# A change to a kernel

A Trainium2 kernel in raw Bass. Each change is traced through the code before it is run; then its result is given, and at the end why.

## The inputs

From the reference program:

~~~python
D_MODEL = 1024
BATCH = 1
SEQ = 512
DEPTH = 1
CHUNK = 64
Q_BLOCK = 128
MEM_LEN = 256
MIX_WIDTH = D_MODEL
FOX_WIDTH = MIX_WIDTH // 2
FOX_HEAD_DIM = 64
FOX_HEADS = FOX_WIDTH // FOX_HEAD_DIM
GLA_WIDTH = MIX_WIDTH - FOX_WIDTH
GLA_HEADS = 4
GLA_VALUE_DIM = GLA_WIDTH // GLA_HEADS
GLA_KEY_DIM = GLA_VALUE_DIM // 2
GLA_KEY_WIDTH = GLA_HEADS * GLA_KEY_DIM
GLA_GATE_RANK = 16
GLA_TAU = 16.0
XATTN_HEADS = 4
XATTN_HEAD_DIM = D_MODEL // XATTN_HEADS
D_FF = 4 * D_MODEL
EPS = 1e-6
IN_SIZES = (FOX_WIDTH, FOX_WIDTH, FOX_WIDTH, FOX_HEADS,
            GLA_KEY_WIDTH, GLA_KEY_WIDTH, GLA_WIDTH, GLA_GATE_RANK, GLA_WIDTH)
IN_WIDTH = sum(IN_SIZES)
HEAD_DIM = 64
DA_HEADS = 8
DA_V_DIM = 2 * HEAD_DIM
NSA_HEADS = 16
NSA_GROUPS = 2
NSA_HPG = NSA_HEADS // NSA_GROUPS
CMP_BLOCK = 32
CMP_STRIDE = 16
CMP_HIDDEN = 256
SLC_BLOCK = 64
SLC_TOPN = 16
WIN = 512
SLC_Q_BLOCK = 64
D_FF_2 = 2816
ROPE_THETA = 10000.0
NEG_INF = -1e30
FORCE_SCORE = 1e9
NSA_GATE_W = 3 * NSA_HEADS
def setup_inputs(seed=0):
    out = dict(first_inputs(seed))
    for name, value in second_inputs(seed + 1).items():
        if name != "x":
            out[name + "_2"] = value
    return out
def setup_inputs(seed=0):
    import zlib
    import numpy as np
    out = dict(_drawn_inputs(seed))
    spreads = {}
    factors = {'norm_mix_g': 2.891,
     'fox_b_f': 3.05,
     'fox_q_norm_g': 8.0,
     'fox_k_norm_g': 8.0,
     'gla_b_gate': 8.0,
     'gla_out_norm_g': 6.88,
     'norm_xattn_g': 8.0,
     'norm_mem_g': 8.0,
     'xattn_q_norm_g': 8.0,
     'xattn_k_norm_g': 8.0,
     'norm_mlp_g': 3.374,
     'ffn1_norm_2': 4.391,
     'mix_norm_2': 3.837,
     'da_head_norm_2': 35.056,
     'cmp_pos_2': 24.956,
     'ffn2_norm_2': 13.514}
    for name, (base, spread) in spreads.items():
        noise = np.random.default_rng([zlib.crc32(name.encode()), seed]).standard_normal(out[name].shape)
        drawn = base * np.exp(spread * noise) if base else spread * noise
        out[name] = __import__('jax').numpy.asarray(drawn.astype(out[name].dtype))
    for name, factor in factors.items():
        out[name] = (out[name] * factor).astype(out[name].dtype)
    return out
~~~

## The kernel

This version passes the check below. Parts that the changes do not touch are left out, as marked.

~~~python
from contextlib import ExitStack
import numpy as np
import concourse.bass as bass
from concourse import mybir
ALU = mybir.AluOpType
ACT = mybir.ActivationFunctionType
F32 = mybir.dt.float32
F32R = mybir.dt.float32r
AX = mybir.AxisListType
PART = 128
T, M, D = 512, 256, 1024
KT = D // PART
PC = 256
QT = T // PART
HALF = 64
D_FF, D_FF2 = 4096, 2816
CMP_L, CMP_S = 32, 16
NCMP = (T - CMP_L) // CMP_S + 1
EPS = 1e-6
NEG = -1e30
BIG = 3e38
LAM_INIT = 0.8 - 0.6
FOX, GLA_KW, GLA_VW = 512, 256, 512
# ... lines 24 to 31 left out
P0, at = {}, 0
# ... lines 33 to 36 left out
    P0[name_] = at
    at += count_
PANELS = at
# ... lines 40 to 46 left out
NROWS = at
CAUSAL_GROUPS = []
# ... lines 49 to 52 left out
NG, NG_XA, NG_NS = len(CAUSAL_GROUPS), 4, 2 + 2 * len(CAUSAL_GROUPS)
CKEY = 32
UINIT = 8
# ... lines 56 to 59 left out
FINIT = 4
# ... lines 61 to 66 left out
NORM = {"mix": 0, "mem": 1, "xattn": 2, "mlp": 3, "ffn1": 4, "mix2": 5, "ffn2": 6, "final": 7}
def constants():
    p = np.arange(PART)
    parts, where, at = [], {}, 0
    def put(name, a):
        nonlocal at
        a = np.asarray(a, np.float32).reshape(PART, -1)
        where[name] = at
        at += a.shape[1]
        parts.append(a)
# ... lines 77 to 87 left out
    put("chunk", np.tile(np.arange(T)[None, :] % HALF != 0, (PART, 1)))
# ... lines 89 to 107 left out
CONSTS, CAT = constants()
N_ROW_LOADS = len(ROWS) + 2
def build(nc, d, out):
    ctx = ExitStack()
    with ctx:
        def sb(name, shape, dt=F32):
            return ctx.enter_context(nc.sbuf_tensor(name, shape, dt))
        def sem(name):
            return ctx.enter_context(nc.semaphore(name))
# ... lines 117 to 122 left out
        wh = sb("wh", [PART, 2, KT, PC], F32R)
        wl = sb("wl", [PART, 2, KT, PC], F32R)
        cst = sb("cst", [PART, CONSTS.shape[1]])
# ... lines 126 to 136 left out
        AW = 16512
        arena = sb("arena", [PART, AW])
        class Arena:
            def __init__(self, at=0):
                self.at = at
            def __call__(self, *shape):
                n = int(np.prod(shape))
                assert self.at + n <= AW, (self.at, n)
                v = arena[:, self.at:self.at + n]
                self.at += n
                if len(shape) == 2:
                    v = v.rearrange("p (a b) -> p a b", a=shape[0])
                elif len(shape) == 3:
                    v = v.rearrange("p (a b c) -> p a b c", a=shape[0], b=shape[1])
                return v
        memT = arena[:, AW - KT * M:].rearrange("p (k t) -> p k t", k=KT)
        def bank(name):
            return ctx.enter_context(nc.psum_tensor(name, [PART, 512], F32))
        pl = [bank("lin0"), bank("lin1")]
        ps = [bank("score0"), bank("score1")]
        pt = [bank("turned0"), bank("turned1")]
        po = [bank("mix0"), bank("mix1")]
        def c_(name, n, rows=PART):
            return cst[0:rows, CAT[name]:CAT[name] + n]
        ident = c_("ident", PART)
        ones = c_("ones", PART)
        eps = c_("eps", 1)
        def gcol(name, k):
            return gT[:, ROWS[name] + k:ROWS[name] + k + 1]
# ... lines 166 to 168 left out
        lin_done = sem("lin_done")
        lin_freed = [sem("lin_freed0"), sem("lin_freed1")]
# ... lines 171 to 185 left out
        cb_f, cb_hi, cb_lo, cb_o, cb_k = (sem("cb_" + n) for n in ("f", "hi", "lo", "o", "k"))
        kd = sem("kd")
        vt_t, vt_c = sem("vt_t"), sem("vt_c")
# ... lines 189 to 192 left out
        A = Arena()
        x_in, mem_in, rows_in, lp_in = A(QT, D), A(M // PART, D), A(PART), A(4, HALF)
        A = Arena()
# ... lines 196 to 199 left out
        A = Arena()
        SM, PB, PTs = A(2, T), A(2, T), A(2, T)
        att_end = A.at
        A = Arena(att_end)
# ... lines 204 to 208 left out
        H_sq, H_std, H_rs = SM, PB, PTs
        assert A.at <= AW - KT * M
        A = Arena()
        G_z, G_e = A(2, T), A(2, T)
        G_b = A(2, T)
        G_dec = A(2, T // HALF)
        G_qk, G_ke, G_v, G_r = A(4, T), A(2, T), A(QT, GLA_VW), A(4, T)
        G_qs, G_ks, G_es, G_vs = A(2, PART), A(2, PART), A(2, PART), A(GLA_VW)
        G_kn, G_at, G_S = A(2, PART), A(2, 2, HALF), A(2, PART)
        G_O = arena[:, 0:QT * GLA_VW].rearrange("p (t n) -> p t n", t=QT)
        assert A.at <= AW - KT * M
        G_lr = [x[0:16, KT - 1, :] for x in (ah, al)]
        A = Arena(att_end)
        C_on, C_q = A(2, QT, M), A(4, T)
        C_Q, C_K = A(KT, T), A(KT, M)
        assert A.at <= AW - KT * M
        C_V = A(2, D)
        C_rs = PTs
        C_sq, C_std = C_on[:, 0].rearrange("p a b -> p (a b)").rearrange("p (a b) -> p a b", a=2), C_q
        A = Arena(N_end)
        E_t, E_u = A(2, T), A(2, T)
        A = Arena(att_end)
        D_on, D_q, D_k = A(2, QT, PART), A(4, T), A(2, T)
        D_raw, D_t = A(4, T), A(2, T)
        D_V, D_g = A(QT, PC), A(2, T)
        A = Arena(att_end)
        S_on, S_qr, S_q = A(2, QT, PART), A(2, T), A(4, T)
        S_mg = A(KT, T)
        S_kd = A(2, 2, T)
        S_v = A(2, QT, PART)
        S_gate = A(QT, 48)
        S_gs = A(QT, 12)
        S_kc, S_vc = A(2, 2 * CKEY), A(2, 4, HALF)
        S_w2k, S_w2v = A(2, PART), A(2, HALF)
        S_h1 = A(2, 2, 2 * NCMP)
        S_gT = A(T)
        S_vT = S_on.rearrange("p a t n -> p a (t n)")
        assert A.at <= AW, A.at
        S_sg = PB
        S_x2 = S_q
        S_bf = SM
        S_kr = PTs
        S_kraw = PB
        B_h, B_l = ([x[:, 2 * a:2 * a + 2, :].rearrange("p a b -> p (a b)")[:, 0:16 * 2 * NCMP].rearrange("p (j g n) -> p j g n", j=16, g=2)
                     for a in range(2)] for x in (ah, al))
        def tiles(w):
            return w.rearrange("(q p) n -> p q n", p=PART)
        w_in, w_in2 = tiles(d["w_in"]), tiles(d["w_in_2"][0])
        w_out, w_out2 = tiles(d["w_out"]), tiles(d["w_out_2"][0])
        xwq, xwkv, xwo = tiles(d["xattn_wq"]), tiles(d["xattn_wkv"]), tiles(d["xattn_wo"])
        mw1, mw2 = tiles(d["mlp_w1"]), tiles(d["mlp_w2"])
        ffw = {n: tuple(tiles(d[f"{n}_{w}_2"][0]) for w in ("w1", "w3", "w2")) for n in ("ffn1", "ffn2")}
        wda, wns = tiles(d["w_proj_da_2"][0]), tiles(d["w_proj_nsa_2"][0])
        cw1 = [tiles(d["cmp_w1_2"][0, a]) for a in range(2)]
        block = ctx.enter_context(nc.Block())
        @block.sync
        def _(sp):
            sp.dma_start(cst[:], d["consts"]).then_inc(ld_const, 16)
            sp.dma_start(x_in, d["x"][0].rearrange("(t p) n -> p t n", p=PART)).then_inc(ld_x, 16)
            n_rows = 0
            for name, r in ROWS.items():
                v = d[name]
                if name in ("fox_q_norm_g", "fox_k_norm_g"):
                    for a in range(2):
                        sp.dma_start(rows_in[r:r + 1, a * HALF:(a + 1) * HALF], v.rearrange("(a n) -> a n", a=1)).then_inc(ld_rows, 16)
                        n_rows += 1
                    continue
                if name == "cmp_pos_2":
                    v = v[0].rearrange("v (j b) e -> (v j) (b e)", b=2)
                elif name == "da_head_norm_2":
                    v = v[0]
                elif len(v.shape) == 2:
                    v = v[0].rearrange("(k p) -> k p", p=PART)
# ... lines 282 to 290 left out
            def load(p, s, src):
                if not (isinstance(p, int) and p < 2):
                    sp.wait_ge(conv_done, p - 1)
                    sp.sem_inc(go_sp, 1)
                sp.dma_start(raw[:, s, 0:src.shape[1], 0:src.shape[2]], src).then_inc(raw_in[s], 16)
            def run(p0, n, w, col, rows=KT):
                if n <= 2:
                    for j in range(n):
                        load(p0 + j, (p0 + j) % 2, w[:, 0:rows, col + j * PC:col + (j + 1) * PC])
                    return
                with sp.Fori(0, n // 2) as i:
                    for j in range(2):
                        load(i * 2 + (p0 + j), (p0 + j) % 2, w[:, 0:rows, bass.ds(i * (2 * PC) + (col + j * PC), PC)])
# ... lines 304 to 343 left out
            def alternate(p0, wa, ca, wb):
                with sp.Fori(0, 4) as i:
                    load(i * 2 + p0, p0 % 2, wa[:, :, bass.ds(i * PC + ca, PC)])
                    load(i * 2 + (p0 + 1), (p0 + 1) % 2, wb[:, :, bass.ds(i * PC, PC)])
# ... lines 348 to 368 left out
        def _(pool):
# ... lines 370 to 372 left out
            def cut(p, s):
                pool.wait_ge(raw_in[s], landed(p, s))
                if not (isinstance(p, int) and p < 2):
                    pool.wait_ge(lin_done, p * 2 - 2)
                nc.gpsimd.tensor_tensor(wh[:, s], raw[:, s], one, ALU.mult).then_inc(hi_done, 1)
                pool.wait_ge(hi_done, p + 1)
                nc.gpsimd.tensor_tensor(wl[:, s], raw[:, s], wh[:, s].bitcast(F32), ALU.subtract).then_inc(conv_done, 1)
            def landed(p, s):
                if isinstance(p, int):
                    return 16 * (p // 2 + 1 + (s == small % 2 and p >= small))
                return p * 8 + (16 + 16 * (s == small % 2) - 8 * s)
# ... lines 384 to 393 left out
        def _(pe):
# ... lines 395 to 398 left out
            pe.sem_inc(gl_i, 2)
            def product(o, w, x, first, last):
                nc.tensor.matmul(o, w[0], x[0], start=first, stop=False)
                nc.tensor.matmul(o, w[0], x[1], start=False, stop=False)
                return nc.tensor.matmul(o, w[1], x[0], start=False, stop=last)
            def begin(p, c):
                if not (isinstance(p, int) and p == 0):
                    pe.wait_ge(lin_freed[c], p)
            def panel_t(p, s, act, n=T, kt=KT, m=PART, each=None, paired=False):
                pe.wait_ge(conv_done, p + 1)
                if paired:
                    begin(p, 0)
                    begin(p, 1)
                    for k in range(kt):
                        each(k)
                        for c in range(2):
                            cols = slice(c * PART, (c + 1) * PART)
                            mm = product(pl[c][:, 0:n], (wh[:, s, k, cols], wl[:, s, k, cols]), (act[0][:, k, 0:n], act[1][:, k, 0:n]), k == 0, k == kt - 1)
                            if k == kt - 1:
                                mm.then_inc(lin_done, 1)
                    return
                for c in range(2):
                    begin(p, c)
                    mc = m if isinstance(m, int) else m[c]
                    for k in range(kt):
# ... lines 424 to 426 left out
                        mm = product(pl[c][0:mc, 0:n], (wh[:, s, k, cols], wl[:, s, k, cols]),
                                     (act[0][:, k, 0:n], act[1][:, k, 0:n]), k == 0, k == kt - 1)
                    mm.then_inc(lin_done, 1)
            def panel_n(p, s, act, cols=(0, PC), tiles_=((0, 1), (2, 3)), only=None, between=None):
                pe.wait_ge(conv_done, p + 1)
                for c in range(2) if only is None else (only,):
# ... lines 433 to 436 left out
                    for j, t in enumerate(tiles_[c]):
                        for k in range(KT):
                            tok = slice(t * PART, (t + 1) * PART)
                            mm = product(pl[c][:, j * n:(j + 1) * n], (act[0][:, k, tok], act[1][:, k, tok]),
                                         (wh[:, s, k, cols[0]:cols[1]], wl[:, s, k, cols[0]:cols[1]]), k == 0, k == KT - 1)
                    mm.then_inc(lin_done, 1)
            X, Y = (xh, xl), (ah, al)
            def normed(call):
                return lambda k: pe.wait_ge(nm_lo, 8 * NORM[call] + k + 1)
            def mean(call, n=T):
                pe.wait_ge(nm_ac, 7 * NORM[call] + 7)
                if NORM[call]:
                    pe.wait_ge(nm_std, NORM[call])
                nc.tensor.matmul(po[0][:, 0:n], ones, N_acc[:, 0:n], start=True, stop=True).then_inc(nm_mm, 1)
            def groups(U, gs):
                n = len(gs)
# ... lines 453 to 475 left out
            def width(g):
                return sum(u["nk"] for u in g)
            def causal_groups(q, k, v, dv):
                gs = []
                for group in CAUSAL_GROUPS:
                    g = []
                    for n, (pr, a, t, col) in enumerate(group):
                        nk = (t + 1) * PART
                        g.append(dict(qk=[(q(pr, a, slice(t * PART, nk)), k(pr, a, nk))], col=col, nk=nk,
                                      pv=[(n * dv, dv, [col + b * PART for b in range(t + 1)], [v(pr, a, b) for b in range(t + 1)])]))
                    gs.append(g)
                return gs
            def turn_back(F, src, at=0):
                f = at % 2
                pe.wait_ge(fin_read, F - 1)
                for t in range(QT):
                    mm = nc.tensor.transpose(pt[f][:, t * PART:(t + 1) * PART], src[:, t, :], ident)
                mm.then_inc(fin_t, 1)
            pe.wait_ge(ld_const, 16)
            pe.wait_ge(ld_rows, 16 * N_ROW_LOADS)
            nc.tensor.transpose(pt[0][:, 0:NROWS], rows_in[0:NROWS, :], cst[0:NROWS, CAT["ident"]:CAT["ident"] + NROWS]).then_inc(st_t, 1)
            pe.wait_ge(ld_x, 16)
            for g in range(1, 17):
# ... lines 499 to 508 left out
            def head_sums(j, tile_sq, lhs):
                if j >= 2:
                    pe.wait_ge(hn_std, j - 1)
                for a, sq in enumerate(tile_sq):
                    mm = nc.tensor.matmul(po[j % 2][:, 0:sq.shape[-1]], lhs, sq, start=(a == 0), stop=(a == len(tile_sq) - 1))
                mm.then_inc(hn_mm, 1)
            def fox_sums(p):
                for c in range(2):
                    pe.wait_ge(lin_freed[c], p + 1)
                    head_sums(2 * (p - P0["fqk"]) + c, [H_sq[:, c, :]], c_("block", PART))
# ... lines 519 to 528 left out
            pe.wait_ge(lam_s, 5)
            nc.tensor.matmul(ps[0][:, 0:1], cst[0:1, CAT["ones"]:CAT["ones"] + PART], lam[0:1, 2:3], start=True, stop=True).then_inc(lam_p, 1)
            pe.wait_ge(lam_d, 1)
            with pe.Fori(0, 2) as i:
# ... lines 533 to 535 left out
                U = i * NG + U0["fox"]
# ... lines 537 to 595 left out
            def pair_sums(p, j, n):
                for c in range(2):
                    pe.wait_ge(lin_freed[c], p + 1)
                head_sums(j, [C_sq[:, c, 0:n] for c in range(2)], ones)
# ... lines 600 to 620 left out
            with pe.Fori(0, 2) as i:
                pe.wait_ge(at_st, i + (A0["xa"] + 1))
                pe.wait_ge(fin_read, i * 4 + F0["xa"])
                U = i * NG_XA + U0["xa"]
# ... lines 625 to 659 left out
            def rotate(o, src):
                nc.tensor.matmul(o[:, :], c_("rot", PART), src, start=True, stop=True).then_inc(rp_t, 1)
            with pe.Fori(0, 2) as r:
                for e in range(2):
# ... lines 664 to 666 left out
                    U = it * NG + U0["da"]
# ... lines 668 to 676 left out
                    def rotate_keys():
                        for c in range(2):
                            pe.wait_ge(lin_freed[c], p + 2)
                            rotate(po[c], D_raw[:, 2 + c, :])
# ... lines 681 to 686 left out
                                            lambda pr, a, b: D_V[:, b, pr * PART:(pr + 1) * PART], PART))
                pe.wait_ge(fin_rs, it + 2)
                for pr in range(2):
                    turn_back(it * 2 + (F0["da"] + pr), D_on[:, pr], pr)
            def alternate(p0, outputs):
                with pe.Fori(0, 4) as i:
                    panel_t(i * 2 + p0, p0 % 2, X)
                    pe.wait_ge(fin_read, outputs)
                    panel_t(i * 2 + (p0 + 1), (p0 + 1) % 2, Y)
            alternate(P0["mda"], F0["ns"])
            p = P0["kv"]
            panel_t(p, p % 2, X)
            for br in range(2):
                panel_t(p + 1 + br, (p + 1 + br) % 2, X)
            q = p + 3
            pe.wait_ge(conv_done, q + 1)
            begin(q, 0)
            for k in range(KT):
                mm = product(pl[0][0:48, :], (wh[:, q % 2, k, 0:48], wl[:, q % 2, k, 0:48]), (xh[:, k, :], xl[:, k, :]), k == 0, k == KT - 1)
            mm.then_inc(lin_done, 2)
            for br in range(2):
                pe.wait_ge(lin_freed[1], p + 2 + br)
                for t in range(QT):
                    mm = nc.tensor.transpose(pt[br][:, t * PART:(t + 1) * PART], S_vT[:, br, t * PART:(t + 1) * PART], ident)
                mm.then_inc(vt_t, 1)
            for br in range(2):
                pe.wait_ge(lin_freed[0], p + 2 + br)
                rotate(po[br], S_kraw[:, br, :])
            pe.wait_ge(lin_freed[0], p + 4)
            for t in range(QT):
                mm = nc.tensor.transpose(ps[0][:, t * 48:(t + 1) * 48], S_gT[0:48, t * PART:(t + 1) * PART], cst[0:48, CAT["ident"]:CAT["ident"] + 48])
            mm.then_inc(vt_t, 1)
            for a in range(2):
                for part in range(2):
                    q = P0["cmp"] + 2 * a + part
                    pe.wait_ge(conv_done, q + 1)
                    for c in range(2):
                        if part == 0:
                            begin(q, c)
                        if part == 0 and c == 0:
                            pe.wait_ge(cb_lo, 2 * a + 2)
                        for k in range(KT):
                            j = part * KT + k
                            cols = slice(c * PART, (c + 1) * PART)
                            mm = product(pl[c][:, 0:2 * NCMP], (wh[:, q % 2, k, cols], wl[:, q % 2, k, cols]),
                                         (B_h[a][:, j].rearrange("p g n -> p (g n)"), B_l[a][:, j].rearrange("p g n -> p (g n)")), j == 0, j == 15)
                        mm.then_inc(lin_done, 1)
            for c in range(2):
                pe.wait_ge(lin_freed[c], P0["cmp"] + 4)
            pe.wait_ge(ld_late, 16 * 6)
            pe.wait_ge(kd, 2)
            for c in range(2):
                mm = nc.tensor.matmul(po[0][:, 0:2 * NCMP], S_w2k[:, c, :], S_h1[:, 0, c, :], start=(c == 0), stop=(c == 1))
            mm.then_inc(cb_o, 1)
            for g in range(2):
                for c in range(2):
                    mm = nc.tensor.matmul(po[1][0:NCMP, g * HALF:(g + 1) * HALF], S_h1[:, 1, c, g * NCMP:(g + 1) * NCMP], S_w2v[:, c, :],
                                          start=(c == 0), stop=(c == 1))
            mm.then_inc(cb_o, 1)
            pe.wait_ge(cb_k, 2)
            with pe.Fori(0, 2) as g:
                kv = bass.ds(g, 1)
                for e in range(2):
                    it = g * 2 + e
                    p = it + P0["nq"]
                    U = it * NG_NS + U0["ns"]
                    panel_t(p, (P0["nq"] + e) % 2, X)
                    if e:
                        pe.wait_ge(at_of, U)
                        for pr in range(2):
                            turn_back(it * 2 + (F0["ns"] - 2 + pr), S_on[:, pr], pr)
                    for c in range(2):
                        pe.wait_ge(lin_freed[c], p + 1)
                        rotate(po[c], S_qr[:, c, :])
                    pe.wait_ge(fin_read, it * 2 + F0["ns"])
                    pe.wait_ge(at_st, it + (A0["ns"] + 1))
                    gs = []
                    for pr in range(2):
                        gs.append([dict(qk=[(S_qr[:, pr, t * PART:(t + 1) * PART], S_kc[:, kv, :].rearrange("p a n -> p (a n)"))], col=t * 2 * CKEY, nk=2 * CKEY,
                                        pv=[(t // 2 * PC, PC, [t // 2 * PART], [S_vc[:, kv].rearrange("p a n d -> p (a n d)")])] if t % 2 else [])
                                   for t in range(QT)])
                    for br in range(2):
                        gs += causal_groups(lambda pr, a, tok: S_q[:, 2 * pr + a, tok], lambda pr, a, nk: S_kd[:, br, kv, 0:nk].rearrange("p a n -> p (a n)"),
                                            lambda pr, a, b: S_v[:, br, b, bass.ds(g * HALF, HALF)], HALF)
                    groups(U, gs)
# ... lines 772 to 788 left out
        def _(act):
# ... lines 790 to 792 left out
            act.sem_inc(ml_hi, 2)
            def tile(p, c):
                act.wait_ge(lin_done, p * 2 + (c + 1))
            def dyn(buf, e):
                return buf[:, bass.ds(e, 1), :].rearrange("p a n -> p (a n)")
            def evac(p, c, dst, func=ACT.Copy, rows=PART, n=T, **kw):
                tile(p, c)
                nc.scalar.activation(dst, pl[c][0:rows, 0:n], func, **kw).then_inc(lin_freed[c], 1)
            def squares(name, src, ready, n=T):
                call = NORM[name]
                for k in range(KT):
                    ready(k)
                    if k >= 2:
                        act.wait_ge(nm_ac, 7 * call + max(k - 2, 1))
                    elif call:
                        act.wait_ge(nm_ac, 7 * call)
                    nc.scalar.activation(N_sq[:, k % 2, 0:n], src[:, k, 0:n], ACT.Square).then_inc(nm_sq, 1)
            def mean(name, n=T):
                act.wait_ge(nm_mm, NORM[name] + 1)
                nc.scalar.activation(N_std[:, 0:n], po[0][:, 0:n], ACT.Sqrt, bias=eps, scale=1.0 / D).then_inc(nm_std, 1)
            def norm_high(name, dst, n=T, after=None, ks=range(KT)):
                if after:
                    act.wait_ge(lin_done, 2 * after)
                for k in ks:
                    act.wait_ge(nm_xn, 8 * NORM[name] + k + 1)
                    nc.scalar.activation(dst[:, k, 0:n], N_xn[:, k % 2, 0:n], ACT.Copy).then_inc(nm_hi, 1)
            def norm(name, ready, dst=xh):
                squares(name, h, ready)
                mean(name)
                if dst is not None:
                    norm_high(name, dst)
            def after(p0):
                return lambda k: act.wait_ge(lin_freed[k % 2], p0 + k // 2 + 1)
            def groups(U, gs):
                n = len(gs)
                for s in range(n + 2):
# ... lines 829 to 844 left out
                    if j >= 0:
# ... lines 846 to 848 left out
                        act.sem_inc(go_act, 1)
                        nc.scalar.activation(PTs[:, j % 2, 0:w], pt[j % 2][:, 0:w], ACT.Copy).then_inc(at_pt, 1)
            def causal_groups(at=0):
                gs = []
                for g in CAUSAL_GROUPS:
                    gs.append(([(t + 1) * PART for _, _, t, _ in g], -1.0, at))
                    at += len(g)
                return gs
            def finish(F, dst, at=0):
                act.wait_ge(fin_t, F + 1)
                act.sem_inc(go_act, 1)
                nc.scalar.activation(dst, pt[at % 2][:, :], ACT.Copy).then_inc(fin_hi, 1)
            act.wait_ge(st_t, 1)
            nc.scalar.activation(gT[:], pt[0][:, 0:NROWS], ACT.Copy).then_inc(st_c, 1)
            for g in range(1, 17):
                if g == 9:
# ... lines 865 to 867 left out
                dst, n = (h[:, g - 1, :], T) if g < 9 else (memT[:, g - 9, :], M)
                nc.scalar.activation(dst, pt[g % 2][:, 0:n], ACT.Copy).then_inc(st_c, 1)
            norm_high("mix", xh)
            act.wait_ge(lam_s, 2)
            nc.scalar.activation(lam[0:1, 0:2], lam[0:1, 0:2], ACT.Exp).then_inc(lam_s, 1)
            def root(j, std, n, width):
                act.wait_ge(hn_mm, j + 1)
                if j >= 2:
                    act.wait_ge(hn_rs, j - 1)
                nc.scalar.activation(std[:, j % 2, 0:n], po[j % 2][:, 0:n], ACT.Sqrt, bias=eps, scale=1.0 / width).then_inc(hn_std, 1)
# ... lines 878 to 880 left out
            tile(p, 1)
            nc.scalar.activation(G_lr[0], pl[1][0:16, :], ACT.Copy).then_inc(gl_hi, 1)
            act.wait_ge(lin_freed[0], p + 1)
            nc.scalar.activation(X_e[0:8, :], X_z[0:8, :], ACT.Abs).then_inc(ls_a, 1)
# ... lines 885 to 888 left out
            for p in range(P0["fqk"], P0["fv"] + 2):
                for c in range(2):
                    tile(p, c)
                    if p < P0["fv"]:
                        k = 2 * (p - P0["fqk"]) + c
                        nc.scalar.activation(X_qk[:, k, :], pl[c][:, :], ACT.Copy)
                        if k >= 2:
                            act.wait_ge(hn_mm, k - 1)
                        nc.scalar.activation(H_sq[:, c, :], pl[c][:, :], ACT.Square).then_inc(lin_freed[c], 1)
                    else:
                        j = p - P0["fv"]
                        nc.scalar.activation(X_v[:, 2 * c:2 * c + 2, j * PC:(j + 1) * PC], pl[c][:, :].rearrange("p (a n) -> p a n", a=2),
                                             ACT.Copy).then_inc(lin_freed[c], 1)
                if P0["fqk"] < p <= P0["fv"]:
                    for c in range(2):
# ... lines 904 to 936 left out
            for j in range(2):
                for c in range(2):
                    p = P0["gv"] + j
                    tile(p, c)
                    nc.scalar.activation(G_v[:, 2 * c:2 * c + 2, j * PC:(j + 1) * PC], pl[c][:, :].rearrange("p (a n) -> p a n", a=2),
                                         ACT.Copy).then_inc(lin_freed[c], 1)
            for j in range(2):
                for c in range(2):
                    evac(P0["gr"] + j, c, G_r[:, 2 * j + c, :], ACT.Silu)
            with act.Fori(0, QT) as i:
                act.wait_ge(gl_i, i * 2 + 2)
                act.sem_inc(go_act, 1)
                nc.scalar.activation(G_vs, dyn(G_v, i), ACT.Copy).then_inc(gl_v, 1)
                act.wait_ge(gl_i, i * 2 + 4)
                act.sem_inc(go_act, 1)
# ... lines 952 to 962 left out
            for hd in range(4):
                act.wait_ge(fin_g, hd + 1)
                nc.scalar.activation(ah[:, 4 + hd, :], G_r[:, hd, :], ACT.Copy).then_inc(fin_hi, 1)
            squares("mem", memT, lambda k: act.wait_ge(fin_read, F0["gla"] + 4), n=M)
            mean("mem", M)
# ... lines 968 to 970 left out
            def evac_pair(p, j, dst, n):
                for c in range(2):
                    tile(p, c)
                    nc.scalar.activation(dst[:, 2 * (j % 4) + c, :], pl[c][:, 0:n], ACT.Copy)
                    if j > 8:
                        act.wait_ge(hn_mm, j)
                    nc.scalar.activation(C_sq[:, c, 0:n], pl[c][:, 0:n], ACT.Square).then_inc(lin_freed[c], 1)
            for j in range(4):
                evac_pair(P0["xk"] + j, 8 + j, C_K, M)
# ... lines 980 to 999 left out
            with act.Fori(0, D_FF // D) as r:
                for j in range(4):
                    for c in range(2):
# ... lines 1003 to 1006 left out
                        act.sem_inc(go_act, 1)
                        nc.scalar.activation(E_t[:, c, :], pl[c][:, :], ACT.Relu).then_inc(lin_freed[c], 1)
                        act.wait_ge(ml_u, m + 1)
                        nc.scalar.activation(ah[:, k, :], E_u[:, c, :], ACT.Copy).then_inc(ml_hi, 1)
            def gated(p, m, j):
                for c in range(2):
                    act.wait_ge(lin_freed[c], p)
                    tile(p, c)
                    act.sem_inc(go_act, 1)
                    nc.scalar.activation(E_t[:, c, :], pl[c][:, :], ACT.Silu).then_inc(lin_freed[c], 1)
                for c in range(2):
                    act.wait_ge(lin_freed[c], p + 2)
                    act.sem_inc(go_act, 1)
                    nc.scalar.activation(ah[:, 2 * j + c, :], E_u[:, c, :], ACT.Copy).then_inc(ml_hi, 1)
            def ffn(name, before):
                norm(name, after(before))
                p0, m0 = P0[name], MLP0[name]
                with act.Fori(0, 2) as r:
                    for j in range(4):
                        gated(r * 12 + (p0 + 2 * j), None, j)
                for j in range(3):
                    gated(p0 + 24 + 2 * j, None, j)
            ffn("ffn1", P0["mlp"] + 28)
            norm("mix2", after(P0["ffn1"] + 30))
            def da_parts(it):
                for pr in range(2):
                    act.wait_ge(fin_g, it * 2 + (4 + pr + 1))
                    act.sem_inc(go_act, 1)
                    nc.scalar.activation(dyn(ah, it * 2 + pr), D_g[:, pr, :], ACT.Copy).then_inc(fin_hi, 1)
            with act.Fori(0, 2) as r:
                for e in range(2):
# ... lines 1038 to 1047 left out
                    for c in range(2):
                        tile(p + 2, c)
                        act.sem_inc(go_act, 1)
                        nc.scalar.activation(D_V[:, 2 * c:2 * c + 2, :], pl[c][:, :].rearrange("p (a n) -> p a n", a=2), ACT.Copy).then_inc(lin_freed[c], 1)
                    groups(it * NG + U0["da"], causal_groups())
                    act.wait_ge(at_of, it * NG + (U0["da"] + NG))
# ... lines 1054 to 1056 left out
                            op = nc.scalar.activation(D_g[:, pr, t * PART:(t + 1) * PART], D_on[:, pr, t, :], ACT.Square,
                                                      accum_out=hss[:, QT * pr + t:QT * pr + t + 1])
                    op.then_inc(fin_ss, 1)
                    act.wait_ge(fin_ss, it + (1 + 1))
                    nc.scalar.activation(hstd[:, 0:8], hss[:, 0:8], ACT.Sqrt, bias=eps, scale=1.0 / PART).then_inc(fin_std, 1)
                da_parts(r * 2 + 1)
            def gates(p0):
                with act.Fori(0, 4) as i:
                    for c in range(2):
                        act.wait_ge(lin_freed[c], i * 2 + p0)
                        tile(i * 2 + p0, c)
                        act.sem_inc(go_act, 1)
                        nc.scalar.activation(S_sg[:, c, :], pl[c][:, :], ACT.Sigmoid).then_inc(lin_freed[c], 1)
            gates(P0["mda"])
            p = P0["kv"]
            for a in range(2):
                tile(p, a)
                for g in range(2):
                    r = slice(g * HALF, (g + 1) * HALF)
                    nc.scalar.activation(S_x2[0:HALF, 2 * a + g, :], pl[a][r, :], ACT.Copy)
                    op = nc.scalar.activation(S_x2[HALF:PART, 2 * a + g, 0:T - 1], pl[a][r, 1:T], ACT.Copy)
                op.then_inc(lin_freed[a], 1)
            for j in range(4):
                act.wait_ge(cb_f, j + 1)
                nc.scalar.activation(B_h[j // 2][:, :, j % 2, :], S_bf[:, j % 2, 0:16 * NCMP].rearrange("p (j n) -> p j n", j=16), ACT.Copy).then_inc(cb_hi, 1)
            for br in range(2):
                evac(p + 1 + br, 0, S_kraw[:, br, :])
                evac(p + 1 + br, 1, S_vT[:, br, :])
            evac(p + 3, 0, S_gT[0:48, :], ACT.Sigmoid, rows=48)
            for br in range(2):
                act.wait_ge(vt_t, br + 1)
                nc.scalar.activation(S_v[:, br].rearrange("p a n -> p (a n)"), pt[br][:, :], ACT.Copy).then_inc(vt_c, 1)
            act.sem_inc(lin_freed[1], 1)
            act.wait_ge(vt_t, 3)
            nc.scalar.activation(S_gate.rearrange("p a n -> p (a n)"), ps[0][:, 0:QT * 48], ACT.Copy).then_inc(vt_c, 1)
            for a in range(2):
                for c in range(2):
                    tile(P0["cmp"] + 2 * a + 1, c)
                    act.sem_inc(lin_freed[c], 1)
                    nc.scalar.activation(S_h1[:, a, c, :], pl[c][:, 0:2 * NCMP], ACT.Gelu_apprx_tanh).then_inc(lin_freed[c], 1)
            act.wait_ge(cb_o, 1)
            act.wait_ge(zero_s, 3)
            for a in range(2):
                half = slice(a * HALF, (a + 1) * HALF)
                op = nc.scalar.activation(S_kc[half, :, a * CKEY:a * CKEY + NCMP], po[0][half, 0:2 * NCMP].rearrange("p (g n) -> p g n", g=2), ACT.Copy)
            op.then_inc(cb_k, 1)
            act.wait_ge(cb_o, 2)
            for n in range(4):
                op = nc.scalar.activation(S_vc[n * CKEY:n * CKEY + NCMP, :, n, :], po[1][0:NCMP, 0:2 * HALF].rearrange("p (g n) -> p g n", g=2), ACT.Copy)
            op.then_inc(cb_k, 1)
            def ns_parts(it):
                for pr in range(2):
                    finish(it * 2 + (F0["ns"] + pr), dyn(ah, it * 2 + pr), pr)
            with act.Fori(0, 2) as g:
                for e in range(2):
                    it = g * 2 + e
                    act.wait_ge(at_s, it * NG_NS + U0["ns"])
                    act.wait_ge(at_st, it + A0["ns"])
                    for c in range(2):
                        evac(it + P0["nq"], c, S_qr[:, c, :])
                    if e:
                        ns_parts(g * 2)
                    groups(it * NG_NS + U0["ns"], [([QT * 2 * CKEY], float(HALF) ** -0.5, None)] * 2 + causal_groups(0) + causal_groups(16))
                ns_parts(g * 2 + 1)
            gates(P0["mnsa"])
            act.wait_ge(lin_done, 2 * P0["wout2"])
            for k in range(KT):
                act.wait_ge(mg_t, 2 + k + 1)
                nc.scalar.activation(ah[:, k, :], S_mg[:, k, :], ACT.Copy).then_inc(mg_hi, 1)
            ffn("ffn2", P0["wout2"])
            norm("final", after(P0["ffn2"] + 30), dst=None)
            for g in range(2 * QT):
                act.wait_ge(out_t, g + 1)
                nc.scalar.activation(O_nat[:, g // 2, (g % 2) * 512:(g % 2 + 1) * 512], pt[g % 2][:, :], ACT.Copy).then_inc(out_c, 1)
        @block.vector
        def _(dve):
# ... lines 1133 to 1141 left out
            def dyn(buf, e):
                return buf[:, bass.ds(e, 1), :].rearrange("p a n -> p (a n)")
            def tile(p, c):
                dve.wait_ge(lin_done, p * 2 + (c + 1))
            def low(dst, full, hi, done):
                nc.vector.tensor_tensor(dst, full, hi.bitcast(F32), ALU.subtract).then_inc(done, 1)
            def accumulate(name, k, n=T):
                call = NORM[name]
                dve.wait_ge(nm_sq, 8 * call + k + 1)
                if k == 1 and call:
                    dve.wait_ge(nm_rs, call)
                if k > 1:
                    dve.wait_ge(nm_ac, 7 * call + k - 1)
                nc.vector.tensor_tensor(N_acc[:, 0:n], N_sq[:, 0, 0:n] if k == 1 else N_acc[:, 0:n], N_sq[:, k % 2, 0:n], ALU.add).then_inc(nm_ac, 1)
# ... lines 1156 to 1169 left out
            def norm_root(name, n):
                dve.wait_ge(nm_std, NORM[name] + 1)
                if NORM[name]:
                    dve.wait_ge(nm_lo, 8 * NORM[name])
                nc.vector.reciprocal(N_rs[:, 0:n], N_std[:, 0:n]).then_inc(nm_rs, 1)
            def norm_low(call, k, n, dst):
                dve.wait_ge(nm_hi, 8 * call + k + 1)
                low(dst[1][:, k, 0:n], N_xn[:, k % 2, 0:n], dst[0][:, k, 0:n], nm_lo)
            def residual(p0, name, scale=1.0):
                for k in range(KT):
                    add(p0 + k // 2, k % 2, h[:, k, :], scale)
                    if name and k >= 2:
                        accumulate(name, k - 1)
                if name:
                    accumulate(name, KT - 1)
            def add(p, c, hk, scale):
                tile(p, c)
                if scale == 1.0:
                    nc.vector.tensor_tensor(hk, pl[c][:, :], hk, ALU.add).then_inc(lin_freed[c], 1)
                else:
                    nc.vector.scalar_tensor_tensor(hk, pl[c][:, :], scale, hk, ALU.mult, ALU.add).then_inc(lin_freed[c], 1)
            def groups(U, gs, out, coefs=None):
                n = len(gs)
                for s in range(n + 3):
# ... lines 1194 to 1208 left out
                    if 0 <= j < n:
                        if "cmp" in gs[j]:
                            dve.wait_ge(cs_s, gs[j]["cmp"] + 1)
                            dve.sem_inc(go_dve, 1)
                        lo, hi = gs[j]["at"]
# ... lines 1214 to 1220 left out
            def score_tiles(tiles_):
                def run(s):
                    for col, nk, mask, scale, at in tiles_:
                        op = nc.vector.tensor_tensor_reduce(out=SM[:, s % 2, col:col + nk], in0=ps[s % 2][:, col:col + nk], in1=mask, scale=scale,
                                                            scalar=BIG, op0=ALU.add, op1=ALU.min, accum_out=negm[:, at:at + 1])
                    op.then_inc(at_m, 1)
                return run
            def causal_groups(at=0):
                gs = []
                for g in CAUSAL_GROUPS:
                    gs.append(dict(scores=score_tiles([(col, (t + 1) * PART, causal[:, T - (t + 1) * PART:], -float(HALF) ** -0.5, at + m)
                                                       for m, (_, _, t, col) in enumerate(g)]), at=(at, at + len(g))))
                    at += len(g)
                return gs
            def finish(F, dst_h, dst_l, at=0):
                dve.wait_ge(fin_hi, F + 1)
                low(dst_l, pt[at % 2][:, :], dst_h, fin_read)
# ... lines 1238 to 1271 left out
            dve.wait_ge(lam_p, 1)
            nc.vector.tensor_copy(lam[:, 3:4], ps[0][:, 0:1]).then_inc(lam_d, 1)
            dve.wait_ge(hn_out, 8)
            with dve.Fori(0, 2) as i:
# ... lines 1276 to 1286 left out
                def out_fox(j):
                    for m, (pr, a, t, _) in enumerate(CAUSAL_GROUPS[j]):
                        at = gs[j]["at"][0] + m
                        op = nc.vector.tensor_scalar(X_on[:, pr, t, a * HALF:(a + 1) * HALF], po[j % 2][:, m * HALF:(m + 1) * HALF], rinv[:, at:at + 1], None, ALU.mult)
                    op.then_inc(at_of, 1)
# ... lines 1292 to 1381 left out
                def out_xa(j):
                    for m in range(2):
                        op = nc.vector.tensor_scalar(C_on[:, j // 2, 2 * (j % 2) + m, :], po[j % 2][:, m * M:(m + 1) * M], rinv[:, 2 * j + m:2 * j + m + 1], None, ALU.mult)
                    op.then_inc(at_of, 1)
# ... lines 1386 to 1390 left out
            def mlp(r):
                for j in range(4):
                    for c in range(2):
                        k = 2 * j + c
                        m = r * 8 + (MLP0["mlp"] + k)
                        dve.wait_ge(lin_freed[c], r * 8 + (P0["mlp"] + j + 1))
                        dve.wait_ge(ml_lo, m - 1)
                        dve.sem_inc(go_dve, 1)
                        nc.vector.tensor_tensor(E_u[:, c, :], E_t[:, c, :], E_t[:, c, :], ALU.mult).then_inc(ml_u, 1)
                        dve.wait_ge(ml_hi, m + 1)
                        low(al[:, k, :], E_u[:, c, :], ah[:, k, :], ml_lo)
# ... lines 1402 to 1406 left out
            def gated(p, m, j):
                for c in range(2):
                    dve.wait_ge(lin_freed[c], p + 1)
                    dve.wait_ge(ml_lo, m)
                    tile(p + 1, c)
                    dve.sem_inc(go_dve, 1)
                    nc.vector.tensor_tensor(E_u[:, c, :], pl[c][:, :], E_t[:, c, :], ALU.mult).then_inc(lin_freed[c], 1)
                for c in range(2):
                    dve.wait_ge(ml_hi, m + (c + 1))
                    low(al[:, 2 * j + c, :], E_u[:, c, :], ah[:, 2 * j + c, :], ml_lo)
            def ffn(name, gain, after):
                norm(name, gain)
                p0, m0 = P0[name], MLP0[name]
                with dve.Fori(0, 2) as r:
                    for j in range(4):
                        gated(r * 12 + (p0 + 2 * j), r * 8 + (m0 + 2 * j), j)
                    residual(r * 12 + (p0 + 8), None, 0.5)
                for j in range(3):
                    gated(p0 + 24 + 2 * j, m0 + 16 + 2 * j, j)
                residual(p0 + 30, after, 0.5)
# ... lines 1427 to 1430 left out
            def da_parts(it):
                for pr in range(2):
                    dve.wait_ge(fin_t, it * 2 + (F0["da"] + pr + 1))
                    dve.sem_inc(go_dve, 1)
                    gain = gT[:, bass.ds(it * 2 + (ROWS["da_head_norm_2"] + pr), 1)]
                    nc.vector.tensor_scalar(D_g[:, pr, :], pt[pr][:, :], gain, 1.0 - LAM_INIT, ALU.mult, ALU.mult).then_inc(fin_g, 1)
                for pr in range(2):
                    dve.wait_ge(fin_hi, it * 2 + (F0["da"] + pr + 1))
                    low(dyn(al, it * 2 + pr), D_g[:, pr, :], dyn(ah, it * 2 + pr), fin_read)
            def da_rope(it, which, src, rot, add):
                for c in range(2):
                    dve.wait_ge(rp_t, it * 4 + (R0["da"] + 2 * which + c + 1))
                    dve.sem_inc(go_dve, 1)
                    nc.vector.tensor_tensor(src[:, c, :], src[:, c, :], cos, ALU.mult)
                    nc.vector.tensor_tensor(D_t[:, c, :], rot[c][:, :], sin, ALU.mult).then_inc(rp_a, 1)
                for c in range(2):
                    dve.wait_ge(rp_a, it * 4 + (RA0["da"] + 2 * which + c + 1))
                    dve.sem_inc(go_dve, 1)
                    op = add(c)
                return op
            dve.wait_ge(zero_s, 1)
            with dve.Fori(0, 2) as r:
                for e in range(2):
# ... lines 1454 to 1456 left out
                    def add_q(c):
                        for a in range(2):
                            half = slice(a * HALF, (a + 1) * HALF)
                            op = nc.vector.tensor_tensor(D_q[half, 2 * c + a, :], D_raw[half, c, :], D_t[half, c, :], ALU.add)
                        return op
                    da_rope(it, 0, D_raw[:, 0:2], ps, add_q).then_inc(rp_b, 1)
                    dve.wait_ge(rp_b, it + 1)
                    da_rope(it, 1, D_raw[:, 2:4], po,
                            lambda c: nc.vector.tensor_tensor(D_k[:, c, :], D_raw[:, 2 + c, :], D_t[:, c, :], ALU.add)).then_inc(at_st, 1)
                    U = it * NG + U0["da"]
                    gs = causal_groups()
                    def coef_da(j):
                        if CAUSAL_GROUPS[j][0][1]:
                            lo, hi = gs[j]["at"]
                            nc.vector.tensor_scalar(coef[:, lo:hi], rinv[:, lo:hi], lam[:, 3:4], None, ALU.mult).then_inc(at_cf, 1)
# ... lines 1472 to 1493 left out
            def merge(p0, adds):
                with dve.Fori(0, 4) as i:
                    for c in range(2):
# ... lines 1497 to 1502 left out
                        dve.sem_inc(go_dve, 1)
                        nc.vector.tensor_tensor(SM[:, c, :] if adds else mg, pl[c][:, :], S_sg[:, c, :], ALU.mult).then_inc(lin_freed[c], 1)
                        if adds:
                            dve.wait_ge(lin_freed[c], p + 1)
# ... lines 1507 to 1548 left out
            def ns_parts(it):
                for pr in range(2):
                    finish(it * 2 + (F0["ns"] + pr), dyn(ah, it * 2 + pr), dyn(al, it * 2 + pr), pr)
            with dve.Fori(0, 2) as g:
                for e in range(2):
# ... lines 1554 to 1556 left out
                    U = it * NG_NS + U0["ns"]
# ... lines 1558 to 1571 left out
                    def cmp_scores(s):
                        w, n = QT * 2 * CKEY, it * 2 + s
                        sm = SM[:, s % 2, 0:w]
                        tiles_ = sm.rearrange("p (u k) -> p u k", k=CKEY)
                        top = negm[:, 32 + 8 * s:40 + 8 * s]
                        nc.vector.tensor_tensor(sm, ps[s % 2][:, 0:w], cmpm, ALU.add).then_inc(cs_a, 1)
                        dve.wait_ge(cs_a, n + 1)
                        dve.sem_inc(go_dve, 1)
                        nc.vector.tensor_reduce(top, tiles_, AX.X, ALU.max).then_inc(cs_m, 1)
                        dve.wait_ge(cs_m, n + 1)
                        dve.sem_inc(go_dve, 1)
                        nc.vector.tensor_tensor(tiles_, tiles_, top.unsqueeze(2).to_broadcast([PART, 2 * QT, CKEY]), ALU.subtract).then_inc(at_m, 1)
                    gs = [dict(scores=cmp_scores, cmp=it * 2 + pr, at=(32 + 8 * pr, 40 + 8 * pr), w=QT * 2 * CKEY) for pr in range(2)]
                    gs += causal_groups(0) + causal_groups(16)
                    def coef_ns(j):
                        lo, hi = gs[j]["at"]
                        if j < 2:
                            gate = S_gs[:, :, 6 * j:6 * j + 6:3]
                            op = nc.vector.tensor_tensor(coef[:, lo:hi].rearrange("p (t a) -> p t a", a=2), rinv[:, lo:hi].rearrange("p (t a) -> p t a", a=2), gate, ALU.mult)
                        else:
                            br = 1 + (j - 2) // NG
                            for m, (pr, a, t, _) in enumerate(CAUSAL_GROUPS[(j - 2) % NG]):
                                col = 6 * pr + 3 * a + br
                                op = nc.vector.tensor_tensor(coef[:, lo + m:lo + m + 1], rinv[:, lo + m:lo + m + 1], S_gs[:, t, col:col + 1], ALU.mult)
                        op.then_inc(at_cf, 1)
# ... lines 1597 to 1620 left out
_INS = ["x", "mem", "norm_mix_g", "w_in", "fox_b_f", "fox_q_norm_g", "fox_k_norm_g", "gla_w_gate2", "gla_b_gate", "gla_out_norm_g", "w_out",
# ... lines 1622 to 1624 left out
def kernel(**inputs):
# ... lines 1626 to 1629 left out
    for name in _INS + ["consts"]:
        a = CONSTS if name == "consts" else np.ascontiguousarray(inputs[name])
        arrays[f"in_{name}_dram"] = a
        d[name] = nc.dram_tensor(f"in_{name}_dram", a.shape, mybir.dt.from_np(a.dtype), kind="ExternalInput").ap()
    out = nc.dram_tensor("out_0_dram", (1, T, D), F32, kind="ExternalOutput").ap()
# ... lines 1635 to 1638 left out
~~~

## The check

Each version is built for the chip and then run in the instruction-level simulator with its race detector on. The run must end, and the outputs must be finite and agree with the reference within bounds. A version can fail by a data race, a semaphore race, a deadlock, NaN or inf, wrong values, a read of memory that it has not written, or a refusal by the build. The simulator fills memory that was never written with NaN and refuses most reads of bytes that still belong to an earlier tile.

## Change 1, to the kernel above

~~~diff
--- before.py
+++ after.py
@@ -242,6 +242,7 @@
         S_w2k, S_w2v = A(2, PART), A(2, HALF)
         S_h1 = A(2, 2, 2 * NCMP)
         S_gT = A(T)
+        S_hT = S_gT.rearrange("p (a n) -> p a n", a=2)
         S_vT = S_on.rearrange("p a t n -> p a (t n)")
         assert A.at <= AW, A.at
         S_sg = PB
@@ -720,19 +721,21 @@
                 for part in range(2):
                     q = P0["cmp"] + 2 * a + part
                     pe.wait_ge(conv_done, q + 1)
-                    for c in range(2):
-                        if part == 0:
-                            begin(q, c)
-                        if part == 0 and c == 0:
-                            pe.wait_ge(cb_lo, 2 * a + 2)
-                        for k in range(KT):
-                            j = part * KT + k
-                            cols = slice(c * PART, (c + 1) * PART)
-                            mm = product(pl[c][:, 0:2 * NCMP], (wh[:, q % 2, k, cols], wl[:, q % 2, k, cols]),
-                                         (B_h[a][:, j].rearrange("p g n -> p (g n)"), B_l[a][:, j].rearrange("p g n -> p (g n)")), j == 0, j == 15)
-                        mm.then_inc(lin_done, 1)
-            for c in range(2):
-                pe.wait_ge(lin_freed[c], P0["cmp"] + 4)
+                    if part == 0:
+                        begin(q, 0)
+                        pe.wait_ge(cb_lo, 2 * a + 2)
+                    for k in range(KT):
+                        j = part * KT + k
+                        mm = product(pl[0][0:2 * NCMP, 0:PC], tuple(x[a][:, j].rearrange("p g n -> p (g n)") for x in (B_h, B_l)),
+                                     (wh[:, q % 2, k, :], wl[:, q % 2, k, :]), j == 0, j == 15)
+                    mm.then_inc(lin_done, 2)
+            for a in range(2):
+                pe.wait_ge(lin_freed[0], P0["cmp"] + 2 * a + 2)
+                for c in range(2):
+                    mm = nc.tensor.transpose(ps[1][:, (2 * a + c) * 2 * NCMP:(2 * a + c + 1) * 2 * NCMP], S_hT[0:2 * NCMP, a, c * PART:(c + 1) * PART],
+                                             cst[0:2 * NCMP, CAT["ident"]:CAT["ident"] + 2 * NCMP])
+                mm.then_inc(vt_t, 1)
+            pe.wait_ge(vt_c, 3 + 2)
             pe.wait_ge(ld_late, 16 * 6)
             pe.wait_ge(kd, 2)
             for c in range(2):
@@ -1090,10 +1093,12 @@
             act.wait_ge(vt_t, 3)
             nc.scalar.activation(S_gate.rearrange("p a n -> p (a n)"), ps[0][:, 0:QT * 48], ACT.Copy).then_inc(vt_c, 1)
             for a in range(2):
-                for c in range(2):
-                    tile(P0["cmp"] + 2 * a + 1, c)
-                    act.sem_inc(lin_freed[c], 1)
-                    nc.scalar.activation(S_h1[:, a, c, :], pl[c][:, 0:2 * NCMP], ACT.Gelu_apprx_tanh).then_inc(lin_freed[c], 1)
+                act.wait_ge(lin_done, 2 * (P0["cmp"] + 2 * a + 2))
+                nc.scalar.activation(S_hT[0:2 * NCMP, a, :], pl[0][0:2 * NCMP, 0:PC], ACT.Gelu_apprx_tanh).then_inc(lin_freed[0], 2)
+                act.sem_inc(lin_freed[1], 2)
+            for a in range(2):
+                act.wait_ge(vt_t, 3 + a + 1)
+                nc.scalar.activation(S_h1[:, a].rearrange("p c n -> p (c n)"), ps[1][:, 4 * a * NCMP:4 * (a + 1) * NCMP], ACT.Copy).then_inc(vt_c, 1)
             act.wait_ge(cb_o, 1)
             act.wait_ge(zero_s, 3)
             for a in range(2):
~~~

### Trace

1. Hunks in order.
 - Layout: `S_hT` is a [128, 2, 256] view of `S_gT`, 512 fp32 columns of the arena. No new space is taken.
 - PE cmp section: the operand roles are swapped. Output goes to `pl[0][0:62, 0:256]` only, `lin_done` rises by 2 per panel, and `begin(q, 1)` is gone. Four transposes into `ps[1]` increment `vt_t`, and `vt_c >= 5` replaces two `lin_freed` waits.
 - ACT cmp section: Gelu goes from `pl[0]` to `S_hT` and raises `lin_freed[0]` by 2. A `sem_inc` raises `lin_freed[1]` by 2. Two copies from `ps[1]` to `S_h1` increment `vt_c`.

2. Shapes of the swapped product. NCMP = (512-32)//16+1 = 31, so 2*NCMP = 62. `B_h[a][:, j]` is [128, 2, 31], contiguous, and flattens to 62 stationary columns. The moving operand `wh[:, q % 2, k, :]` is [128, 256]. The output is 62 partitions by 256 fp32, 1 KiB, within one bank. `product` issues hi·hi, hi·lo and lo·hi with the new names in the w and x places, so the three terms are the same. j runs 0..7 in part 0 and 8..15 in part 1; `j == 0` starts and `j == 15` stops. Only one group is open in `pl[0]`, so no second start clears its bits. The result is the old one with rows and columns exchanged. The operands are of the same tensors as before and suit TensorE.

3. Does `lin_done` still count two per panel? Each (a, part) ends with `mm.then_inc(lin_done, 2)`. Cut's wait `p * 2 - 2` needs whole panels, so it still means that the earlier panel is consumed. ACT waits `2 * (P0["cmp"] + 2 * a + 2)`, which is reached only after part 1 of a. The increment is on the last matmul of the panel, and the Trainium skill's TensorE page states that matmuls complete in program order, so the count speaks for all 48 matmuls of that panel.

4. `lin_freed`. With p = P0["kv"], four panels precede cmp, so both counters stand at p+4 = cmp; `[1]` gets its fourth from `act.sem_inc(lin_freed[1], 1)`. At a=0, `begin(cmp, 0)` needs cmp and is met. Gelu a=0 takes `[0]` to cmp+2, and `begin(cmp+2, 0)` for a=1 needs exactly that, so the overwrite of `pl[0]` follows the read. Gelu a=1 gives cmp+4, and `[1]` gets 2+2. The printed index p+3 for the gate panel and the four cmp panels place nq at cmp+4, so `begin(P0["nq"], c)` is met on both. The `sem_inc` of `[1]` does not wait for an activation, but the last reader of `pl[1]` was the `S_vT` evacuation. PE already waited for it through `pe.wait_ge(lin_freed[1], p + 2 + br)`, and ACT waits on `vt_t` after that. The removed `begin(q, 1)` guarded a bank that cmp no longer writes.

5. `S_hT` over the gate bytes. `S_gT[0:48]` is read by the four transposes that bring `vt_t` to 3. ACT runs `act.wait_ge(vt_t, 3)` before the Gelus, so the overwrite comes after those reads. Gelu writes rows 0:62 and all 256 columns for each a; the transposes read rows 0:62 after `lin_freed[0] >= cmp+2a+2`, which that Gelu increments on completion. No unwritten byte is read.

6. Transpose geometry. In is [62, 128], identity [62, 62], out [128, 62] at columns (2a+c)*62, so a=0 fills 0..123 and a=1 fills 124..247. The copy reads 124a to 124a+124, which is c-major and then (g n), the layout of `S_h1[:, a]`. The values land correctly. All arena, PSUM and constant operands are fp32.

7. Counts of `vt_t` and `vt_c`. PE raises `vt_t` to 3 and then to 4 and 5; ACT waits for 4 and 5. `vt_c` is 2+1, then 5, and `pe.wait_ge(vt_c, 3 + 2)` needs all of them. That wait precedes the `S_h1` matmuls and the first nq scores, so later writes of `ps[1]` follow both copies. No wait cycle appears: the PE transposes need only Gelus, and the Gelus need only `lin_done`. Other waits on `vt_c` in the left-out DVE lines cannot be seen.

8. Is `ps[1]` safe within this section? Both values of a share that one bank, on all 128 partitions. PE order is: cmp a=0, cmp a=1, then transposes for a=0 (wait cmp+2), then for a=1 (wait cmp+4). ACT order is: Gelu 0, Gelu 1, copy 0 (wait `vt_t` 4), copy 1 (wait `vt_t` 5). While ACT runs Gelu 1, `lin_freed[0]` is already cmp+2, so PE does the a=0 transposes and `vt_t` becomes 4. Gelu 1 then finishes, and its increment releases the a=1 transposes, which write `ps[1]` columns 124..247. ACT next issues copy 0, whose wait is met, reading `ps[1]` columns 0..123.

9. Does anything order copy 0 against the a=1 transposes? PE does not wait on `vt_c` until after the a=1 transposes, and copy 0 waits only for `vt_t >= 4`, not 5. So neither waits for the other. Both are released around the end of Gelu 1, so an overlap is the natural timing. The bytes are disjoint, but the Trainium skill's PSUM page says that a TensorE write and a ScalarE read of one bank and quadrant at once raise a collision, with disjoint columns included, and that the hardware does not arbitrate. It asks for guarding by bank and quadrant. All four quadrants are shared here.

10. Contrast with the neighbours. The `S_v` copies read `pt[br]`, one bank per br, with a count each, and the `S_kc` copy reads `po[0]` while PE fills `po[1]`. The new section alone, among these, lets a reader start on half of a bank while PE fills the other half.

11. Weighing. Shapes, values, counts and buffer lifetimes close. What remains is the unordered pair in bank `ps[1]`: the a=1 transposes against ACT's copy of a=0. It comes before any output and is likely on the natural schedule. The forecast is a data race by PSUM bank conflict; the remaining doubt is whether the detector judges by bank or by byte.

Verdict before the run: it fails with a data race (chance of passing: 17 in 100).

### Result

The version failed with a data race.

~~~text
PsumBankConflict: PSUM bank conflict (core 0): PE WRITE(score1) and the earlier Activation READ(score1) both use PSUM bank 3, partitions 0-31, and nothing orders them: the earlier instruction is Activation instruction #662 and engine PE is only synchronized with Activation instructions through #661.
Prior Instruction I-10763 : ACT Activation wait:S[vt_t]>=4 out=[dt.float32@arena_set+15600:[[16512, 128], [1, 124]]] in=[dt.float32@score1_set:[[512, 128], [1, 124]], 0, 1, 0] func=ActivationFunctionType.Copy  update:S[vt_c]++1
Current Instruction I-6581 :  PE Matmult wait:S[lin_freed0]>=127 out=[dt.float32@score1_set+124:[[512, 128], [1, 62]]] in=[dt.float32@cst_set:[[3278, 62], [1, 62]], dt.float32@arena_set+16104:[[16512, 62], [1, 128]]] start_tensor_calc=True stop_tensor_calc=True is_transpose=True tile_size=(64, 128) tile_position=(0, 0) 
~~~

## Trying a fix

Step 9 found it: bank 3 `score1` is `ps[1]`; I-10763 with `vt_t` >= 4 is copy 0, I-6581 at column 124 with `lin_freed0` >= 127 the first `a=1` transpose. Making both copies wait for `vt_t` 5 orders them behind all four transposes.

~~~diff
--- before.py
+++ after.py
@@ -1098,5 +1098,5 @@
                 act.sem_inc(lin_freed[1], 2)
             for a in range(2):
-                act.wait_ge(vt_t, 3 + a + 1)
+                act.wait_ge(vt_t, 3 + 2)
                 nc.scalar.activation(S_h1[:, a].rearrange("p c n -> p (c n)"), ps[1][:, 4 * a * NCMP:4 * (a + 1) * NCMP], ACT.Copy).then_inc(vt_c, 1)
             act.wait_ge(cb_o, 1)
~~~

Copy 0 now starts only after the last transpose into `ps[1]`, and PE writes that bank again only after `vt_c` reaches 5. No cycle arises: the transposes need `lin_freed[0]` from the two Gelus, which ACT issues before either copy. Counts and space are unchanged. What remains is a second fault that the first one hid, likely in left-out vector lines that wait on `vt_c` or `lin_freed`; steps 4 to 7 make that less probable. Chance of passing: 87 in 100.

The patched version passed the check.

The run confirms that the order fault is gone and that no second one shows; the patched version was not run on a chip. The patch cures the fault: `act.wait_ge(vt_t, 3 + 2)` puts both copies behind the last transpose, an order the bank needs in one direction or the other. It gives up the overlap of copy 0 with the `a=1` transposes; the change's swapped product stays whole.

## Why change 1 failed

The rule that decides the case is the Trainium skill's, on its PSUM page: two engines on one bank and quadrant conflict, disjoint columns included. Before the change each c had its own bank `pl[c]`; PE wrote it again only after `begin(q, c)`, which waits for the Gelu read of that bank. That page measured TensorE-write against ScalarE-read as an error with mostly wrong reads, so on a chip an overlap could spoil the copy.

The trace in hindsight. The forecast before the first run was right, and for the right cause. Step 9 decided it, on the order laid out in step 8.

Two phrases are false. The first is in step 1: "Four transposes into `ps[1]` increment `vt_t`". `mm.then_inc` stands after the inner loop over c, so two of the four increment it; step 7 already counts 4 and 5 correctly. The second is in step 3, "all 48 matmuls of that panel": after the change a panel has KT = 8 products of three matmuls, which is 24, and 48 is the count for both panels of one a. The argument from program order there does not depend on that number.

The doubt in step 11, bank or byte, is settled: the check judges by bank and partitions. The doubt in step 7 about left-out waits on `vt_c` did not decide the case, and the patched version, with the same counts, passed. Step 4's place for nq rested partly on the left-out panel table.

To carry over. When two results share a PSUM bank and a quadrant and each is released to ScalarE or VectorE by its own count, check that the read of the first is ordered, one way or the other, against TensorE's writes of the second; disjoint columns do not protect it.
